# Filler matmuls in the tensor engine's idle stretches, with the head-square sums and the MLP-gate spread redistributed among weight units

A Trainium2 kernel in raw Bass, reviewed for correctness before it was run.

## The reference

~~~python
import math
import jax, jax.numpy as jnp
from jax import lax
import numpy as np
D_MODEL = 2048
BATCH = 1
SEQ = 512
DEPTH = 1
GRID_W = 64
ROPE_THETA = 10000.0
Q_BLOCK = 128
EPS = 1e-6
HEAD_DIM = 128
HA = 8
HKV = 2
G_A = HA // HKV
HB = 8
QK_NOPE = 128
QK_ROPE = 64
V_DIM = 128
KV_RANK = 512
QK_B = QK_NOPE + QK_ROPE
W_QA = HA * HEAD_DIM
W_KA = HKV * HEAD_DIM
W_VA = HKV * HEAD_DIM
W_QB = HB * QK_B
W_CKV = KV_RANK
W_KPE = QK_ROPE
W_IN = W_QA + W_KA + W_VA + W_QB + W_CKV + W_KPE
MIX_A = HA * HEAD_DIM
MIX_B = HB * V_DIM
MIX_W = MIX_A + MIX_B
D_FF = 4 * D_MODEL
N_MOD = 6
kernel_name = "hybrid_gqa_mla_axialrope_block"
def rms_norm(x, g):
    xf = x.astype(jnp.float32)
    y = xf * lax.rsqrt(jnp.mean(xf * xf, axis=-1, keepdims=True) + EPS)
    return (y * g.astype(jnp.float32)).astype(x.dtype)
def rope_tables_2d(seq_len, dim):
    rows = seq_len // GRID_W
    r, cl = jnp.meshgrid(jnp.arange(rows), jnp.arange(GRID_W), indexing="ij")
    row = r.reshape(-1).astype(jnp.float32)
    col = cl.reshape(-1).astype(jnp.float32)
    half = dim // 2
    inv = ROPE_THETA ** (-jnp.arange(0, half, 2, dtype=jnp.float32) / half)
    ang_r = row[:, None] * inv[None, :]
    ang_c = col[:, None] * inv[None, :]
    ang = jnp.concatenate([ang_r, ang_r, ang_c, ang_c], axis=-1)
    return jnp.cos(ang), jnp.sin(ang)
def _rotate_half(v):
    h = v.shape[-1] // 2
    return jnp.concatenate([-v[..., h:], v[..., :h]], axis=-1)
def apply_rope_2d(x, cos, sin):
    half = x.shape[-1] // 2
    rot = jnp.concatenate([_rotate_half(x[..., :half]), _rotate_half(x[..., half:])], axis=-1)
    return (x.astype(jnp.float32) * cos + rot.astype(jnp.float32) * sin).astype(x.dtype)
def gqa_blocked(q, k, v):
    B, _, _, S, D = q.shape
    scale = 1.0 / math.sqrt(D)
    def block(i):
        qb = lax.dynamic_slice_in_dim(q, i * Q_BLOCK, Q_BLOCK, axis=3)
        s = jnp.einsum("bkgqd,bksd->bkgqs", qb, k).astype(jnp.float32) * scale
        p = jax.nn.softmax(s, axis=-1).astype(v.dtype)
        return jnp.einsum("bkgqs,bksd->bkgqd", p, v)
    o = lax.map(block, jnp.arange(S // Q_BLOCK))
    o = jnp.transpose(o, (1, 0, 4, 2, 3, 5))
    return o.reshape(B, S, HA * D)
def mla_blocked(q_nope, q_pe, k_nope, k_pe, v):
    B, H, S, _ = q_nope.shape
    scale = 1.0 / math.sqrt(QK_B)
    def block(i):
        qn = lax.dynamic_slice_in_dim(q_nope, i * Q_BLOCK, Q_BLOCK, axis=2)
        qp = lax.dynamic_slice_in_dim(q_pe, i * Q_BLOCK, Q_BLOCK, axis=2)
        s = (jnp.einsum("bhqd,bhsd->bhqs", qn, k_nope)
             + jnp.einsum("bhqr,bsr->bhqs", qp, k_pe)).astype(jnp.float32) * scale
        p = jax.nn.softmax(s, axis=-1).astype(v.dtype)
        return jnp.einsum("bhqs,bhsd->bhqd", p, v)
    o = lax.map(block, jnp.arange(S // Q_BLOCK))
    o = jnp.transpose(o, (1, 0, 3, 2, 4))
    return o.reshape(B, S, H * V_DIM)
def setup_inputs(seed: int = 0) -> dict:
    key = jax.random.key(seed)
    ks = jax.random.split(key, 20)
    f = jnp.float32
    def w(k, shape, fan_in):
        return jax.random.normal(k, shape, f) * (fan_in ** -0.5)
    def gain(k, shape):
        return 1.0 + 0.05 * jax.random.normal(k, shape, f)
    L = DEPTH
    return {
        "x": jax.random.normal(ks[0], (BATCH, SEQ, D_MODEL), f),
        "c": jax.random.normal(ks[1], (BATCH, D_MODEL), f),
        "w_ada": w(ks[2], (L, D_MODEL, N_MOD * D_MODEL), D_MODEL),
        "b_ada": 0.02 * jax.random.normal(ks[3], (L, N_MOD * D_MODEL), f),
        "g_pre_attn": gain(ks[4], (L, D_MODEL)),
        "w_in": w(ks[5], (L, D_MODEL, W_IN), D_MODEL),
        "g_q_a": gain(ks[6], (L, HEAD_DIM)),
        "g_k_a": gain(ks[7], (L, HEAD_DIM)),
        "g_ckv": gain(ks[8], (L, KV_RANK)),
        "w_kv_b": w(ks[9], (L, KV_RANK, HB * (QK_NOPE + V_DIM)), KV_RANK),
        "g_out_a": gain(ks[10], (L, MIX_A)),
        "g_out_b": gain(ks[11], (L, MIX_B)),
        "w_out": w(ks[12], (L, MIX_W, D_MODEL), MIX_W),
        "g_post_attn": gain(ks[13], (L, D_MODEL)),
        "g_pre_mlp": gain(ks[14], (L, D_MODEL)),
        "w_mlp_in": w(ks[15], (L, D_MODEL, D_FF), D_MODEL),
        "w_mlp_out": w(ks[16], (L, D_FF, D_MODEL), D_FF),
        "g_post_mlp": gain(ks[17], (L, D_MODEL)),
    }
def reference(x, c, w_ada, b_ada, g_pre_attn, w_in, g_q_a, g_k_a, g_ckv, w_kv_b,
              g_out_a, g_out_b, w_out, g_post_attn, g_pre_mlp, w_mlp_in, w_mlp_out,
              g_post_mlp):
    B, S, _ = x.shape
    cos_a, sin_a = rope_tables_2d(S, HEAD_DIM)
    cos_b, sin_b = rope_tables_2d(S, QK_ROPE)
    c_act = jax.nn.silu(c)
    offs = np.cumsum([0, W_QA, W_KA, W_VA, W_QB, W_CKV, W_KPE])
    for l in range(DEPTH):
        mod = c_act @ w_ada[l] + b_ada[l]
        sh_a, sc_a, gt_a, sh_m, sc_m, gt_m = [m[:, None, :] for m in jnp.split(mod, N_MOD, axis=-1)]
        h = rms_norm(x, g_pre_attn[l]) * (1.0 + sc_a) + sh_a
        proj = h @ w_in[l]
        q_a, k_a, v_a, q_b, ckv, k_pe = [proj[..., offs[i]:offs[i + 1]] for i in range(6)]
        q_a = rms_norm(q_a.reshape(B, S, HA, HEAD_DIM), g_q_a[l]).transpose(0, 2, 1, 3)
        k_a = rms_norm(k_a.reshape(B, S, HKV, HEAD_DIM), g_k_a[l]).transpose(0, 2, 1, 3)
        v_a = v_a.reshape(B, S, HKV, HEAD_DIM).transpose(0, 2, 1, 3)
        q_a = apply_rope_2d(q_a, cos_a, sin_a).reshape(B, HKV, G_A, S, HEAD_DIM)
        k_a = apply_rope_2d(k_a, cos_a, sin_a)
        o_a = gqa_blocked(q_a, k_a, v_a)
        q_b = q_b.reshape(B, S, HB, QK_B).transpose(0, 2, 1, 3)
        q_nope = q_b[..., :QK_NOPE]
        q_pe = apply_rope_2d(q_b[..., QK_NOPE:], cos_b, sin_b)
        kv = rms_norm(ckv, g_ckv[l]) @ w_kv_b[l]
        kv = kv.reshape(B, S, HB, QK_NOPE + V_DIM).transpose(0, 2, 1, 3)
        k_nope, v_b = kv[..., :QK_NOPE], kv[..., QK_NOPE:]
        k_pe = apply_rope_2d(k_pe, cos_b, sin_b)
        o_b = mla_blocked(q_nope, q_pe, k_nope, k_pe, v_b)
        o = jnp.concatenate([rms_norm(o_a, g_out_a[l]), rms_norm(o_b, g_out_b[l])], axis=-1)
        o = o @ w_out[l]
        x = x + gt_a * rms_norm(o, g_post_attn[l])
        h = rms_norm(x, g_pre_mlp[l]) * (1.0 + sc_m) + sh_m
        y = jnp.square(jax.nn.relu(h @ w_mlp_in[l])) @ w_mlp_out[l]
        x = x + gt_m * rms_norm(y, g_post_mlp[l])
    return x
_drawn_inputs = setup_inputs
def setup_inputs(seed=0):
    import zlib
    import numpy as np
    out = dict(_drawn_inputs(seed))
    spreads = {}
    factors = {'g_pre_attn': 7.518,
     'g_q_a': 8.0,
     'g_k_a': 8.0,
     'g_ckv': 3.505,
     'g_out_a': 3.224,
     'g_out_b': 3.352}
    for name, (base, spread) in spreads.items():
        noise = np.random.default_rng([zlib.crc32(name.encode()), seed]).standard_normal(out[name].shape)
        drawn = base * np.exp(spread * noise) if base else spread * noise
        out[name] = __import__('jax').numpy.asarray(drawn.astype(out[name].dtype))
    for name, factor in factors.items():
        out[name] = (out[name] * factor).astype(out[name].dtype)
    return out
~~~

## The kernel before

This version passed the check below.

Parts that the change does not touch are left out, as marked.

~~~python
import math
from contextlib import ExitStack
import numpy as np
import concourse.bass as bass
from concourse import mybir
F32, F32R = mybir.dt.float32, mybir.dt.float32r
ACT, ALU, AX = mybir.ActivationFunctionType, mybir.AluOpType, mybir.AxisListType
P = 128
T = 512
NT = T // P
D = 2048
KD = D // P
COLS = 512
NB = D // COLS
QROWS = 2
RING = 4
HEADS = 8
RANK = 512
KR = RANK // P
ROPE_B = 64
D_FF = 4 * D
GROUPS = 8
FCH = D_FF // GROUPS // P
EPS = 1e-6
SCALE_A = 1.0 / math.sqrt(128)
SCALE_B = 1.0 / math.sqrt(128 + ROPE_B)
SH_A, SC_A, GT_A, SH_M, SC_M, GT_M = [i * D for i in range(6)]
UNITS_D = KD // QROWS
X_BANKS = 4
TURN_BANK = (4, 5, 7, 4)
START_RING, PROJ_RING = 2 * RING, 6
HALF = 2 * COLS
QH = 7
MODS = 2 * NB
# ... lines 35 to 50 left out
PROJ_RAW = phase_raw(MODS) + 3
PROJ_W = start_n(MODS, 0)
PROJ_BLOCKS = 4
# ... lines 54 to 57 left out
KV_RAW = proj_raw(PROJ_BLOCKS + 1, 0)
KV_W = PROJ_W + PROJ_BLOCKS * UNITS_D
KV_UNITS = 8
OUT_RAW = KV_RAW + 2 * KV_UNITS
OUT_W = KV_W + KV_UNITS
OUT_RAW_N, OUT_W_N = 2 * UNITS_D + 4, UNITS_D
MLP_RAW = OUT_RAW + NB * OUT_RAW_N
MLP_W = OUT_W + NB * OUT_W_N
UP_UNITS = 2 * UNITS_D
MLP_N = UP_UNITS
GATE_AFTER = (6, 8, 14, 15)
GATE_N = len(GATE_AFTER)
MLP_RAW_N = MLP_N + GATE_N
MLP_RAW_FIRST = MLP_RAW - MLP_RAW_N + MLP_N + 2 * GATE_N
MLP_RAW_LAST = MLP_RAW_FIRST + MLP_RAW_N * (GROUPS - 1)
MLP_RAW_END = MLP_RAW_LAST + MLP_N
FIRST_AFTER = {3: [1], 7: [2, 3], 11: [4, 5]}
FIRST_SPLIT = 6
PAIRS = FCH // 2
HALF_T = T // 2
SLOTS = 7
DN_W = MLP_W + MLP_N * GROUPS
DN_UNITS = 2 * SLOTS
PRODUCTS = (("11", 0), ("12", 1), ("11", 2), ("22", 3), ("e", 4), ("21", 6), ("21", 5))
LAST = GROUPS - 1
LAST_W = DN_W + 2 * DN_UNITS * LAST
LAST_UNITS = NB * PAIRS
LAST_RING = 8
# ... lines 86 to 117 left out
def build(nc, a, out, x1_dram, y_dram):
    with ExitStack() as ctx:
        sem = lambda name: ctx.enter_context(nc.semaphore(name))
        base, KB = 16512, 1024
        room = ctx.enter_context(nc.sbuf_tensor("room", [P, 53000], F32))
# ... lines 123 to 219 left out
        psum = ctx.enter_context(nc.psum_tensor("bank", [P, 8, COLS], F32))
# ... lines 221 to 277 left out
        Q_B = 1536
        q_cols = lambda h: slice(Q_B + 192 * h, Q_B + 192 * h + P)
        PROJ = [3072, 0, 512, 1024, "rot"]
        TURNS = [4, 4, 4, 2, 4]
        STATS = {1: 1, 2: 4, 3: 4, 4: 2}
        TURNS_SUM = [int(np.sum(TURNS[:b])) for b in range(len(TURNS) + 1)]
# ... lines 284 to 293 left out
        O_ORDER = [*range(KD // 2, KD), *range(KD // 2)]
        out_rows = lambda j: (j + UNITS_D // 2) % UNITS_D
        def at_out(n, j):
            r = 3 * j if j < 4 else 2 * j + 4
            if isinstance(n, int):
# ... lines 299 to 339 left out
        def _(sp):
# ... lines 341 to 460 left out
            for k in (2, 3, 4):
                values(0, k)
            sp.wait_ge(y_ready, GROUPS * PAIRS)
            values(0, 6)
            sp.wait_ge(y_saved, 16 * GROUPS * PAIRS)
            values(0, 5)
            weights(0, 1, "11")
            def dn_loads(g, np, behind=True):
                def free(n):
                    return lambda: wait_dn(sp, dn_lo, g, np, DN_UNITS, n)
# ... lines 471 to 514 left out
            for t in range(NT):
                for first, blocks in ((0, 2), (2, 2)) if t < NT - 1 else ((0, 2), (2, 1), (3, 1)):
                    sp.wait_ge(out_ready, 4 * t + first + blocks)
                    cols = slice(first * COLS, (first + blocks) * COLS)
                    sp.dma_start(out_d[t][:, cols], x1_back[t][:, cols]).then_inc(out_saved, 16)
# ... lines 520 to 540 left out
        def _(act):
# ... lines 542 to 618 left out
            for c in range(NB + 1, MODS):
# ... lines 620 to 627 left out
                if c == NB + 1:
# ... lines 629 to 633 left out
                    act.dma_start(g_k[:], a["g_k_a"].partition_broadcast(P)[:, 0, :]).then_inc(tab_landed, 16)
            def copy_out(b, s=None, tiles=None):
                s = s or sets[b % 2]
                if b == 0:
# ... lines 638 to 650 left out
                else:
                    for t in range(NT):
                        if tiles and t < NT - 1:
                            act.wait_ge(tiles, t + 1)
                        elif tiles:
                            act.wait_ge(w_used, KV_W + 8)
# ... lines 657 to 673 left out
            for b in range(1, PROJ_BLOCKS + 1):
                for j in range(UNITS_D):
# ... lines 676 to 692 left out
                    if j == 5 and b == 1:
                        act.wait_ge(rstd_ready, 1)
                        for t in range(NT):
                            nc.scalar.activation(tok[:, t, :], sets[0][t][:], ACT.Copy, scale=rstd[:, t, 0:1]).then_inc(copied, 1)
                    if j == 7 and b == 1:
                        act.wait_ge(kr_sum, 1)
# ... lines 699 to 750 left out
            def head_squares(H):
                act.wait_ge(sq_ready, H - 1)
                nc.scalar.activation(sq[:], bank[6][:], ACT.Square).then_inc(o_done, 1)
            def turned_hi(t, H):
                act.wait_ge(p_turned, H * 4 + (t + 1))
                nc.scalar.activation(pt_hi[:, :, t * P:(t + 1) * P], bank[TURN_BANK[t]][:].rearrange("p (c n) -> p c n", c=NT), ACT.Copy).then_inc(pt_hi_done, 1)
            def o_high(i):
                k = O_ORDER[i]
                nc.scalar.activation(o_hi[:, k, :], q_o[:, k, :], ACT.Copy, scale=gains[:, 3 * KD + k:3 * KD + k + 1]).then_inc(o_hi_done, 1)
            def attend(cur, nxt):
                H = cur[2]
# ... lines 762 to 788 left out
            A = lambda h: (0, h, h)
            B = lambda h: (1, h, h + HEADS)
# ... lines 791 to 802 left out
            act.wait_ge(s_done, 4 * 2 * HEADS)
            act.wait_ge(o_done, 2 * HEADS - 1)
            for i in range(4, 7):
                o_high(i)
            act.wait_ge(pv_done, 2 * HEADS)
            head_out(2 * HEADS)
            head_squares(2 * HEADS)
            act.wait_ge(o_done, 2 * HEADS)
            for i in range(7, KD):
                o_high(i)
# ... lines 813 to 881 left out
            def relu_pair(g, f, pr):
                for m in range(2):
                    c = 2 * pr + m
                    if not isinstance(g, int) or g * FCH + 4 * f + c >= 2:
                        act.wait_ge(y_done, g * FCH + (4 * f + c - 1))
                    nc.scalar.activation(tmp_u[m][:], sets[f][c][:], ACT.Relu).then_inc(relu_done, 1)
            def pair_hi(g, f, pr):
                if isinstance(g, int) and g == LAST:
                    act.wait_ge(y_done, g * FCH + 4 * f + 2 * pr + 2)
                else:
                    act.wait_ge(y_mixed, pair_count(g, f, pr, 4, 4))
# ... lines 893 to 905 left out
                else:
                    pair_hi(g, f, 1)
            def mlp_group(g, first=False, last=False):
                for j in range(FIRST_SPLIT if first else 0, MLP_N):
                    r, w = at_mlp(g, j)
                    split_hi(r, w)
                    if 3 <= j < 6 and not first:
                        if j == 3:
                            act.wait_ge(w_used, w.count(1, 1 - 4))
                        after_up(g - 1, 1, j - 3)
                    if UNITS_D + 3 <= j < UNITS_D + 6:
                        if j == UNITS_D + 3:
                            act.wait_ge(w_used, w.count(1, 1 - 4))
                        after_up(g, 0, j - UNITS_D - 3)
                    if last and j == UNITS_D + 1:
                        act.wait_ge(gm_reduced, 1)
                        for n in range(NB):
                            nc.scalar.activation(gm_acc[:, n * COLS:(n + 1) * COLS], sets[1][n][:], ACT.Copy).then_inc(gm_copied, 1)
            def unit_hi(g, np, u):
                i, h = divmod(u, 2)
                w, blk = at_dn(g, np, u), PRODUCTS[i][0]
                act.wait_ge(w_used, w.count(1, 1 - RING))
                if i in (0, 3, 5):
                    wait_weights(act, g, np, blk)
                else:
                    wait_dn(act, w_mixed, g, np, 8, {1: 3, 2: 5, 4: 1, 6: 7}[i] + h)
                nc.scalar.activation(hi[w.slot()][:], weight(np, i, h)[:], ACT.Copy).then_inc(hi_ready, 1)
            def last_hi(j):
                w = At(LAST_W + j)
                act.wait_ge(w_used, w.count(1, 1 - RING))
                act.wait_ge(last_landed[j % LAST_RING], 16 * (j // LAST_RING + 1))
# ... lines 937 to 971 left out
        def _(dve):
# ... lines 973 to 979 left out
            def modulate(at, j, acc):
                wait_raw(dve, at)
                for q in range(QROWS):
# ... lines 983 to 991 left out
                    else:
                        own.step(ins)
            def modulate_wide(at, k, acc, first):
                wait_raw(dve, at)
                w = raw[at.slot()][:].rearrange("p q n -> p (q n)")
# ... lines 997 to 1075 left out
            def h_low(n):
                k = n % KD
                dve.wait_ge(h_hi_ready, n + 1)
                tt(h_lo[:, k, :], h_f32[k % 4][:], h_hi[:, k, :].bitcast(F32), ALU.subtract).then_inc(h_ready, 1)
            def x_scale(t):
                dve.wait_ge(x_sqrt, t + 1)
# ... lines 1082 to 1164 left out
            for b in range(1, PROJ_BLOCKS + 1):
                heads = {2: 4, 3: 4, 4: 2}.get(b)
                for j in range(UNITS_D):
                    at = raw_at(b, j)
                    split_lo(at, At(PROJ_W + UNITS_D * (b - 1) + j))
                    if j == 0 and b == 4:
                        dve.wait_ge(mod_reduced, MODS + 1)
                        nc.vector.tensor_copy(mod_m[:, 0:8], sets[0][0][:, 0:8]).then_inc(mod_read, 1)
                    if b < PROJ_BLOCKS:
                        modulate_wide(at.plus(1), UNITS_D * ((b - 1) % 2) + j, mod_acc[(b - 1) // 2][:], b % 2 == 1 and j == 0)
# ... lines 1175 to 1235 left out
            for j in range(KV_UNITS):
                split_lo(At(KV_RAW + 2 * j), At(KV_W + j))
                if j == 0:
                    dve.wait_ge(c_ready, KR)
                    dve.wait_ge(mod_reduced, MODS + 2)
                    nc.vector.tensor_copy(mod_m[:, 8:16], sets[1][0][:, 0:8])
                    ts(q_bias[:], sets[1][0][:, 8:8 + QH], SCALE_B, None, ALU.mult).then_inc(mod_read, 1)
                if j >= 4:
                    dve.wait_ge(copied, 4 * 4 + j - 3)
# ... lines 1245 to 1277 left out
            def row_max(t, H):
                dve.wait_ge(s_done, H * 4 + (t + 1))
                nc.vector.reduce_max(top[:, t:t + 1], bank[t][:], AX.X, negate=True).then_inc(nb_ready, 1)
            def invert(t, H):
                dve.wait_ge(exp_done, H * 4 + (t + 1))
# ... lines 1283 to 1288 left out
            def turned_lo(t, H):
                dve.wait_ge(pt_hi_done, H * 4 + (t + 1))
                tt(pt_lo[:, :, t * P:(t + 1) * P], bank[TURN_BANK[t]][:].rearrange("p (c n) -> p c n", c=NT),
                   pt_hi[:, :, t * P:(t + 1) * P].bitcast(F32), ALU.subtract).then_inc(pt_done, 1)
            def o_low(i):
                k = O_ORDER[i]
                dve.wait_ge(o_hi_done, i + 1)
                stt(o_lo[:, k, :], q_o[:, k, :], gains[:, 3 * KD + k:3 * KD + k + 1], o_hi[:, k, :].bitcast(F32), ALU.mult, ALU.subtract).then_inc(o_ready, 1)
            def out_low(j, q):
                r, w = at_out(0, j)
# ... lines 1299 to 1335 left out
            def attend(cur, nxt):
                H = cur[2]
# ... lines 1338 to 1361 left out
            A = lambda h: (0, h, h)
            B = lambda h: (1, h, h + HEADS)
# ... lines 1364 to 1387 left out
            tt(shf_m[:, 0:8], mod_m[:, KD:KD + 8], bias[:, SH_M // P:SH_M // P + 8], ALU.add)
            dve.wait_ge(sq_reduced, 1)
            own.step(ts(stat_v[:, 0:2, :], bank[7][:, 16:24].rearrange("p (g t) -> p g t", g=2), 1.0 / (HEADS * P), EPS, ALU.mult, ALU.add))
            dve.sem_inc(r_var, 1)
# ... lines 1392 to 1473 left out
            def mix_pair(g, f, pr):
# ... lines 1475 to 1477 left out
                for m in range(2):
                    c = 2 * pr + m
                    dve.wait_ge(relu_done, g * FCH + (4 * f + c + 1))
                    dst = y_mix[:, 6 * m:6 * m + 2, :].rearrange("p a n -> p (a n)")
                    stt(dst, sets[f][c][:], 0.0, tmp_u[m][:], ALU.max, ALU.mult).then_inc(y_done, 1)
                if isinstance(g, int) and g == LAST:
                    return
                dve.wait_ge(y_done, g * FCH + (4 * f + 2 * pr + 2))
                a21, a11, s1, s2, s4, s3, a22, a12 = (y_mix[:, k, :] for k in range(SLOTS + 1))
                tt(s1, a21, a22, ALU.add).then_inc(y_mixed, 1)
# ... lines 1488 to 1499 left out
            def after_up(g, f, step):
# ... lines 1501 to 1505 left out
                else:
                    pair_lo(g, f, 1)
            def mlp_group(g, first=False):
                for j in range(FIRST_SPLIT if first else 0, MLP_N):
                    r, w = at_mlp(g, j)
# ... lines 1511 to 1520 left out
            mlp_group(GROUPS - 1)
            def dn_group(g, np, first=False, after=lambda u: None):
                def unit_lo(u):
                    i, h = divmod(u, 2)
# ... lines 1525 to 1579 left out
            def evict(g, np, i):
# ... lines 1581 to 1584 left out
                if isinstance(g, int) and g == 0:
                    if np == 0 and i == SLOTS - 2:
                        dve.wait_ge(y_saved, 16 * GROUPS * PAIRS)
                    ins = nc.vector.tensor_copy(dst, psum[:, b:b + 2, :])
                else:
# ... lines 1590 to 1613 left out
            def last_tile_sum(t):
# ... lines 1615 to 1617 left out
                dve.wait_ge(last_evicted, 2 * (NB - 1) + t + 1)
                tt(z_last[:, t, :], y, gm_acc[:, (NB - 1) * COLS:NB * COLS], ALU.mult).then_inc(z_ready, 1)
            def last_tile_out(t):
                dve.wait_ge(y_sq, NT * (NB - 1) + t + 1)
# ... lines 1622 to 1638 left out
            FOLDS = ((2, 0), (3, 1), (4, 2), (3, 2), (1, 4), (6, 4), (5, 0))
# ... lines 1640 to 1651 left out
                    if j == 7:
                        dve.wait_ge(folded, len(FOLDS))
                    last_evict((j - 7) // PAIRS)
                if j == 11:
                    gate(0)
                if j == 14:
                    gate(1)
            for t in range(NT):
                last_tile_sum(t)
                if t == 0:
                    gate(NB - 2)
                last_tile_out(t)
        @block.tensor
        def _(pe):
            mm = nc.tensor.matmul
            def unit_tokens(w, acc, act_hi, act_lo, k0, first, last, tiles=None, only=range(NT), behind_first=None):
                s = w.slot()
                for t in only:
                    if t and tiles:
                        ins.then_inc(tiles, 1)
                    if t == 1 and behind_first:
                        behind_first()
                    for q in range(QROWS):
                        k = k0 + q
                        xh, xl = act_hi[:, k, t * P:(t + 1) * P], act_lo[:, k, t * P:(t + 1) * P]
                        mm(acc[t][:], xh, hi[s][:, q, :], start=first and q == 0, stop=False)
                        mm(acc[t][:], xh, lo[s][:, q, :], start=False, stop=False)
                        ins = mm(acc[t][:], xl, hi[s][:, q, :], start=False, stop=last and q == QROWS - 1)
                if t == NT - 1:
                    ins.then_inc(w_used, 1)
            def unit_columns(w, acc, act_hi, act_lo, k0, first, last):
                s = w.slot()
                for n in range(4):
                    for q in range(QROWS):
                        k = k0 + q
                        wh, wl = hi[s][:, q, n * P:(n + 1) * P], lo[s][:, q, n * P:(n + 1) * P]
                        mm(acc[n][:], wh, act_hi[:, k, :], start=first and q == 0, stop=False)
                        mm(acc[n][:], wh, act_lo[:, k, :], start=False, stop=False)
                        ins = mm(acc[n][:], wl, act_hi[:, k, :], start=False, stop=last and q == QROWS - 1)
                ins.then_inc(w_used, 1)
            pe.wait_ge(const_landed, 16)
            pe.wait_ge(vec_landed, 16 * 7)
            width = 3 * KD + 2 * HEADS + KR
            nc.tensor.transpose(bank[4][:, 0:width], vec_rows[0:width, 0, :], ident[0:width, 0:width]).then_inc(vec_turned, 1)
            nc.tensor.transpose(bank[5][:, 0:6 * KD], vec_rows[0:6 * KD, 1, :], ident[0:6 * KD, 0:6 * KD]).then_inc(vec_turned, 1)
            def turn_x(t):
# ... lines 1698 to 1743 left out
            def rotary_unit(cb):
# ... lines 1745 to 1747 left out
                for kk in range(4):
                    k = 4 * cb + kk
                    for m in range(2):
                        wh, wl = (x[s][:].rearrange("p q n -> p (q n)")[:, m * COLS + kk * P:m * COLS + (kk + 1) * P] for x in (hi, lo))
                        mm(bank[4 + m][:], wh, h_hi[:, k, :], start=k == 0, stop=False)
                        mm(bank[4 + m][:], wh, h_lo[:, k, :], start=False, stop=False)
                        ins = mm(bank[4 + m][:], wl, h_hi[:, k, :], start=False, stop=k == KD - 1)
                ins.then_inc(w_used, 1)
            pe.wait_ge(vec_ready, 2)
            pe.wait_ge(ones_ready, 1)
            tile_after = {1: 0, 2: 1, 3: 2, 5: 3}
            for u in range(UNITS_D):
                sum_row(u)
                if u in tile_after:
                    pe.wait_ge(x_normed, tile_after[u] + 1)
                    turn_x(tile_after[u])
            pe.wait_ge(mod_summed, 1)
            for j in range(4):
                ins = mm(bank[4 + j][:, 0:1], sum_at(0, 0)[:, j * P:(j + 1) * P], ones[:, 0:1], start=False, stop=True)
            ins.then_inc(mod_reduced, 1)
            pe.wait_ge(x_t_ready, KD)
            head_unit(0, 0)
            head_unit(0, 1)
            head_unit(0, 2, halfway=1)
            head_unit(0, 3)
            for cb in range(1, NB):
                head_unit(cb, 0)
                head_unit(cb, 1)
                reduce_start(cb + 1)
                head_unit(cb, 2)
                head_unit(cb, 3)
            for cb in range(NB):
                if cb == 0:
                    pe.wait_ge(heads_out, 4)
                latent_unit(cb, 0)
                latent_unit(cb, 1)
# ... lines 1784 to 1802 left out
            for b in range(1, PROJ_BLOCKS + 1):
                for j in range(UNITS_D):
# ... lines 1805 to 1818 left out
                    if j == 4 and b == 1:
                        pe.wait_ge(tab_landed, 16 * 6)
                        pe.wait_ge(c_sq, 4)
                        pe.wait_ge(copied, 4)
                        mm(bank[0][:], rot[:], tmp[0][:], start=True, stop=True).then_inc(kr_turned, 1)
                    if j == 4 and b == 3:
                        pe.wait_ge(mod_summed, MODS + 1)
# ... lines 1826 to 1865 left out
            def scores(grp, h, H, t, at):
# ... lines 1867 to 1877 left out
                if grp:
                    both = qr_stack[:, at // 2 % 2, at % 2, t * P:(t + 1) * P]
                    mm(bank[t][:], both, kr_hi[:], start=False, stop=False)
                    ins = mm(bank[t][:], both, kr_lo[:, at % 2, :], start=False, stop=True)
                ins.then_inc(s_done, 1)
            def turn_probs(t, H):
                if t < 2:
                    pe.wait_ge(p_act_ready, H * 2 + (t + 1))
                else:
                    pe.wait_ge(p_dve_ready, H * 2 + (t - 1))
                behind = {0: 0, 1: -2, 2: -1, 3: 1}[t]
                if not isinstance(H, int):
                    pe.wait_ge(pt_done, H * 4 + behind)
                elif H * 4 + behind > 0:
                    pe.wait_ge(pt_done, H * 4 + behind)
                for c in range(NT):
                    ins = nc.tensor.transpose(bank[TURN_BANK[t]][:, c * P:(c + 1) * P], prob[:, t, c * P:(c + 1) * P], ident[:])
                ins.then_inc(p_turned, 1)
            def wait_out(n, j):
                pe.wait_ge(raw_used, at_out(n, j)[0].count(1, 1))
                pe.wait_ge(o_ready, 2 * j + 2)
                if j == 0:
                    pe.wait_ge(comb_ready, n)
                if j == 4:
                    pe.wait_ge(z_done, n * 4)
                    pe.wait_ge(r_ready, 1)
            def out_unit(n, j, only=range(NT)):
                unit_tokens(at_out(n, j)[1], sets[j // 4], o_hi, o_lo, QROWS * out_rows(j), j % 4 == 0, j % 4 == 3, only=only)
            def attend(H, nxt, values, values_n):
                if H == 0:
                    pe.wait_ge(exp_done, 1)
                    scores(*nxt[0:3], 0, nxt[3])
                    pe.wait_ge(copied, 4 * 8 + 1)
                turn_probs(0, H)
                if H == 0:
                    pe.wait_ge(copied, 4 * 8 + 2)
                turn_probs(1, H)
                if H and nxt:
                    scores(*nxt[0:3], 0, nxt[3])
                if H == 0:
                    pe.wait_ge(copied, 4 * 9)
                if nxt is None:
                    pe.wait_ge(exp_done, 4 * 2 * HEADS)
                    wait_out(0, 0)
                    out_unit(0, 0, only=(0, 1))
                turn_probs(2, H)
                if H == 0:
                    pe.wait_ge(mod_summed, MODS + 3)
                    for n in range(8):
                        ins = mm(bank[6][:, n:n + 1], mod_acc[2][:, n * P:(n + 1) * P], ones[:, 0:1], start=True, stop=True)
                    ins.then_inc(mod_reduced, 1)
                turn_probs(3, H)
# ... lines 1930 to 1932 left out
                else:
                    out_unit(0, 0, only=(2, 3))
                pe.wait_ge(pt_done, H * 4 + 4)
                if H < HEADS:
                    pe.wait_ge(v_ready, values_n)
                else:
                    pe.wait_ge(v_staged, values_n)
                if H == 0:
                    pe.wait_ge(mod_read, MODS + 3)
                pe.wait_ge(o_done, H)
                vh, vl = values
                for c in range(NT):
                    v = slice(c * P, (c + 1) * P)
                    mm(bank[6][:], vh[:, v], pt_hi[:, c, :], start=c == 0, stop=False)
                    mm(bank[6][:], vh[:, v], pt_lo[:, c, :], start=False, stop=False)
                    ins = mm(bank[6][:], vl[:, v], pt_hi[:, c, :], start=False, stop=c == NT - 1)
                ins.then_inc(pv_done, 1)
            for t in range(NT):
                scores(0, 0, 0, t, 0)
            latent_out(8, 1, sets[1])
            vg0 = stage["v"]
            for h in range(HEADS - 1):
                attend(h, (0, h + 1, h + 1, h + 1), *((vg0, 1) if h < HEADS // 2 else (vg1, 2)))
            attend(HEADS - 1, (1, 0, HEADS, 0), vg1, 2)
            for h in range(HEADS - 1):
                attend(h + HEADS, (1, h + 1, h + 1 + HEADS, h + 1), stage["v"], h + 1)
            attend(2 * HEADS - 1, None, stage["v"], HEADS)
            def sum_squares():
                pe.wait_ge(sq_ready, 2 * HEADS - 1)
                pe.wait_ge(pt_done, 4 * 2 * HEADS)
                pe.wait_ge(o_done, 2 * HEADS)
                for g in range(2):
                    for t in range(NT):
                        c = 16 + 4 * g + t
                        tile = slice(t * P, (t + 1) * P)
                        ins = mm(bank[7][:, c:c + 1], sq_sum[:, g, tile], ones[:, 0:1], start=True, stop=g == 0)
                        if g:
                            ins = mm(bank[7][:, c:c + 1], sq[:, tile], ones[:, 0:1], start=False, stop=True)
                ins.then_inc(sq_reduced, 1)
            def spread_ga(n):
                pe.wait_ge(a_out, n * 4 + 4)
                pe.wait_ge(ga_summed, n + 1)
                src = ga_acc[:, bass.ds(n & 1, 1), :].rearrange("p a n -> p (a n)") if not isinstance(n, int) else ga_acc[:, n & 1, :]
                mm(bank[0][:], ones[:], src, start=True, stop=True).then_inc(ga_reduced, 1)
            def out_block(n, first=False):
                for j in range(1 if first else 0, UNITS_D):
                    wait_out(n, j)
                    out_unit(n, j)
                    if j == 1 and first:
                        sum_squares()
                    if j == 6:
                        spread_ga(n)
            out_block(0, first=True)
            with pe.Fori(1, NB - 1) as n:
                out_block(n)
            for j in range(4):
                wait_out(NB - 1, j)
                out_unit(NB - 1, j)
            for t in range(NT):
                for j in range(4, 8):
                    if t == 0:
                        wait_out(NB - 1, j)
                    s = at_out(NB - 1, j)[1].slot()
                    for q in range(QROWS):
                        k = QROWS * out_rows(j) + q
                        xh, xl = o_hi[:, k, t * P:(t + 1) * P], o_lo[:, k, t * P:(t + 1) * P]
                        mm(bank[4 + t][:], xh, hi[s][:, q, :], start=j == 4 and q == 0, stop=False)
                        mm(bank[4 + t][:], xh, lo[s][:, q, :], start=False, stop=False)
                        ins = mm(bank[4 + t][:], xl, hi[s][:, q, :], start=False, stop=j == 7 and q == QROWS - 1)
                    if t == NT - 1:
                        ins.then_inc(w_used, 1)
                    elif j == 7:
                        ins.then_inc(b_tile, 1)
                if t == 0:
                    spread_ga(NB - 1)
                    pe.wait_ge(mod_summed, MODS + 4)
                    for n in range(8):
                        ins = mm(bank[1][:, n:n + 1], mod_acc[3][:, n * P:(n + 1) * P], ones[:, 0:1], start=True, stop=True)
                    ins.then_inc(mod_reduced, 1)
            pe.wait_ge(comb_ready, NB)
            pe.wait_ge(mod_read, MODS + 4)
            def turn_x1(k, t, out_bank):
                return nc.tensor.transpose(out_bank[:, t * P:(t + 1) * P], z_tok[:, t, k * P:(k + 1) * P], ident[:])
            pe.wait_ge(b_sum, 4 * NB)
            for t in range(NT):
                pe.wait_ge(xn_ready, t + 1)
                for k in range(4):
                    ins = turn_x1(k, t, bank[4 + k])
                    if t == NT - 1:
                        ins.then_inc(xn_turned, 1)
            pe.wait_ge(row_done, 4 * NB)
            def first_columns():
                w = at_mlp(0, 0)[1]
                s = w.slot()
                pe.wait_ge(raw_used, at_mlp(0, 0)[0].count(1, 1))
                pe.wait_ge(h2_hi_done, 1)
                for n in range(4):
                    mm(bank[n][:], hi[s][:, 0, n * P:(n + 1) * P], h2_hi[:, 0, :], start=True, stop=False)
                    mm(bank[n][:], lo[s][:, 0, n * P:(n + 1) * P], h2_hi[:, 0, :], start=False, stop=False)
                pe.wait_ge(h2_ready, 1)
                for n in range(4):
                    mm(bank[n][:], hi[s][:, 0, n * P:(n + 1) * P], h2_lo[:, 0, :], start=False, stop=False)
                pe.wait_ge(h2_ready, 2)
                for n in range(4):
                    wh, wl = hi[s][:, 1, n * P:(n + 1) * P], lo[s][:, 1, n * P:(n + 1) * P]
                    mm(bank[n][:], wh, h2_hi[:, 1, :], start=False, stop=False)
# ... lines 2039 to 2041 left out
            def up_block(g, f, before=lambda j: None, rest=range(UNITS_D)):
                for j in rest:
# ... lines 2044 to 2046 left out
                    if j == 0 and not (isinstance(g, int) and g == 0):
                        pe.wait_ge(y_done, g * FCH + (4 * f - 4))
                    unit_columns(w, sets[f], h2_hi, h2_lo, QROWS * j, j == 0, j == UNITS_D - 1)
            def dn_products(g, np):
                for i in range(SLOTS):
# ... lines 2052 to 2056 left out
                    for h in range(2):
# ... lines 2058 to 2060 left out
                        for m in range(2):
                            for q in range(QROWS):
                                j = 2 * h + q
                                yh, yl = (y_use[k][:, j, x, m * P:(m + 1) * P] for x in range(2))
                                mm(bank[b + m][:], yh, hi[s][:, q, :], start=j == 0, stop=False)
                                mm(bank[b + m][:], yh, lo[s][:, q, :], start=False, stop=False)
# ... lines 2067 to 2070 left out
                    pe.wait_ge(h2_ready, 2 * j + 2)
                    pe.wait_ge(xn_rest, NT)
                    for k in range(2 * j + 2, 2 * j + 6):
                        for t in range(NT):
                            ins = turn_x1(k, t, bank[4 + k % 4])
                        ins.then_inc(xn_turned, 1)
                pe.wait_ge(h2_ready, 2 * j + 2)
            first_columns()
            up_block(0, 0, before_first, range(1, UNITS_D))
            pe.wait_ge(h2_ready, KD)
            up_block(0, 1)
            with pe.Fori(1, GROUPS - 1) as g:
                up_block(g, 0)
                up_block(g, 1)
            def spread_gm(j):
                if j == UNITS_D - 2:
                    pe.wait_ge(y_done, (GROUPS - 1) * FCH)
                    for n in range(NB):
                        ins = mm(sets[1][n][:], ones[:], gm_acc[:, n * COLS:(n + 1) * COLS], start=True, stop=True)
                    ins.then_inc(gm_reduced, 1)
            up_block(GROUPS - 1, 0, spread_gm)
            pe.wait_ge(gm_copied, NB)
            up_block(GROUPS - 1, 1)
            dn_products(0, 0)
            pe.wait_ge(y_done, GROUPS * FCH)
            dn_products(0, 1)
            with pe.Fori(1, LAST) as g:
                for np in range(2):
                    dn_products(g, np)
            def last_products(n, j, t):
                s = At(LAST_W + n * PAIRS + j).slot()
                b = 4 * (1 - n % 2) + t
                for q in range(QROWS):
                    yh, yl = (y_use[2 * q + t // 2][:, j, x, (t % 2) * P:(t % 2 + 1) * P] for x in range(2))
                    mm(bank[b][:], yh, hi[s][:, q, :], start=j == 0 and q == 0, stop=False)
                    mm(bank[b][:], yh, lo[s][:, q, :], start=False, stop=False)
                    ins = mm(bank[b][:], yl, hi[s][:, q, :], start=False, stop=j == PAIRS - 1 and q == QROWS - 1)
                return ins
            for k in range(4):
                pe.wait_ge(y_landed[k], 16 * GROUPS)
            for n in range(NB - 1):
                pe.wait_ge(*((evicted, 2 * SLOTS * LAST - 2), (evicted, 2 * SLOTS * LAST), (last_evicted, 2))[n])
                for j in range(PAIRS):
                    pe.wait_ge(dn_lo, 2 * DN_UNITS * LAST + n * PAIRS + j + 1)
                    for t in range(NT):
                        ins = last_products(n, j, t)
                    ins.then_inc(w_used, 1)
            pe.wait_ge(last_evicted, 4)
            for t in range(NT):
                for j in range(PAIRS):
                    if t == 0:
                        pe.wait_ge(dn_lo, 2 * DN_UNITS * LAST + (NB - 1) * PAIRS + j + 1)
                    ins = last_products(NB - 1, j, t)
                ins.then_inc(last_tile, 1)
        @block.gpsimd
        def _(pool):
            own = Chain(pool, pool_own)
            tt = nc.gpsimd.tensor_tensor
            nc.gpsimd.memset(ones[:], 1.0).then_inc(ones_ready, 1)
            pool.wait_ge(ones_ready, 1)
            pool.wait_ge(heads_out, HEADS)
            own.step(nc.gpsimd.memset(kr_lo[64:128, 0, :].bitcast(F32), 0.0))
            own.step(nc.gpsimd.memset(kr_lo[0:64, 1, :].bitcast(F32), 0.0))
            def add_squares(H, grp):
                pool.wait_ge(o_done, H + 1)
                if not (isinstance(H, int) and H == 0):
                    pool.wait_ge(sq_ready, H)
                tt(sq_sum[:, grp, :], sq_sum[:, grp, :], sq[:], ALU.add).then_inc(sq_ready, 1)
            cp = nc.gpsimd.tensor_copy
            flat = lambda x: x.rearrange("p a n -> p (a n)")
            def stage_q(grp, h, H):
                pool.wait_ge(s_done, H * 4 - 4)
                if grp:
                    pool.wait_ge(bias_added, QH)
# ... lines 2145 to 2185 left out
            for t in range(1, NT):
                pool.dma_start(x_res[:, t, :], x_d[t]).then_inc(res_landed, 16)
            pool.wait_ge(sq_reduced, 1)
            pool.dma_start(x_res[:, 0, :], x_d[0]).then_inc(res_landed, 16)
            for n in range(NB):
# ... lines 2191 to 2220 left out
def kernel(**inputs):
# ... lines 2222 to 2226 left out
    aps = {name: nc.dram_tensor("in_" + name, v.shape, F32, kind="ExternalInput").ap() for name, v in arrays.items()}
    out = nc.dram_tensor("out", (1, T, D), F32, kind="ExternalOutput").ap()
    x1_dram = nc.dram_tensor("x1_dram", (T, D), F32, kind="Internal").ap()
    y_dram = nc.dram_tensor("y_dram", (GROUPS, SLOTS, P, PAIRS, T), F32, kind="Internal").ap()
# ... lines 2231 to 2233 left out
def tables():
    f = np.float32
    row, col = (np.arange(T) // 64).astype(f), (np.arange(T) % 64).astype(f)
    def angles(dim):
# ... lines 2238 to 2241 left out
        sign = np.tile(np.repeat(np.array([-1, 1], f), dim // 4), 2)
# ... lines 2243 to 2252 left out
~~~

## The change

The change aims to keep the PE clock from dropping in the places where the tensor engine waits for other engines. It issues throwaway fp32r matmuls into a PSUM bank whose next real accumulation restarts it. It also spreads the small `sum_squares` matmuls over the tiles of output unit 2. The four `spread_gm` matmuls become one per up-projection unit, each waiting only for its own bank. A Pool memset gives the first filler a defined operand.

~~~diff
--- before.py
+++ after.py
@@ -917,9 +917,9 @@
                         if j == UNITS_D + 3:
                             act.wait_ge(w_used, w.count(1, 1 - 4))
                         after_up(g, 0, j - UNITS_D - 3)
                     if last and j == UNITS_D + 1:
-                        act.wait_ge(gm_reduced, 1)
+                        act.wait_ge(gm_reduced, NB)
                         for n in range(NB):
                             nc.scalar.activation(gm_acc[:, n * COLS:(n + 1) * COLS], sets[1][n][:], ACT.Copy).then_inc(gm_copied, 1)
             def unit_hi(g, np, u):
                 i, h = divmod(u, 2)
@@ -1663,9 +1663,12 @@
                 last_tile_out(t)
         @block.tensor
         def _(pe):
             mm = nc.tensor.matmul
-            def unit_tokens(w, acc, act_hi, act_lo, k0, first, last, tiles=None, only=range(NT), behind_first=None):
+            def keep_busy(n, out_bank, held, moving):
+                for _ in range(n):
+                    mm(out_bank, held, moving, start=True, stop=True)
+            def unit_tokens(w, acc, act_hi, act_lo, k0, first, last, tiles=None, only=range(NT), behind_first=None, behind=None):
                 s = w.slot()
                 for t in only:
                     if t and tiles:
                         ins.then_inc(tiles, 1)
@@ -1676,10 +1679,14 @@
                         xh, xl = act_hi[:, k, t * P:(t + 1) * P], act_lo[:, k, t * P:(t + 1) * P]
                         mm(acc[t][:], xh, hi[s][:, q, :], start=first and q == 0, stop=False)
                         mm(acc[t][:], xh, lo[s][:, q, :], start=False, stop=False)
                         ins = mm(acc[t][:], xl, hi[s][:, q, :], start=False, stop=last and q == QROWS - 1)
+                    if behind and t < NT - 1:
+                        behind(t)
                 if t == NT - 1:
                     ins.then_inc(w_used, 1)
+                    if behind:
+                        behind(t)
             def unit_columns(w, acc, act_hi, act_lo, k0, first, last):
                 s = w.slot()
                 for n in range(4):
                     for q in range(QROWS):
@@ -1764,8 +1771,9 @@
             pe.wait_ge(mod_summed, 1)
             for j in range(4):
                 ins = mm(bank[4 + j][:, 0:1], sum_at(0, 0)[:, j * P:(j + 1) * P], ones[:, 0:1], start=False, stop=True)
             ins.then_inc(mod_reduced, 1)
+            keep_busy(7, bank[0][:], h_lo[:, KD - 1, 0:P], h_lo[:, KD - 1, :])
             pe.wait_ge(x_t_ready, KD)
             head_unit(0, 0)
             head_unit(0, 1)
             head_unit(0, 2, halfway=1)
@@ -1900,10 +1908,10 @@
                     pe.wait_ge(comb_ready, n)
                 if j == 4:
                     pe.wait_ge(z_done, n * 4)
                     pe.wait_ge(r_ready, 1)
-            def out_unit(n, j, only=range(NT)):
-                unit_tokens(at_out(n, j)[1], sets[j // 4], o_hi, o_lo, QROWS * out_rows(j), j % 4 == 0, j % 4 == 3, only=only)
+            def out_unit(n, j, only=range(NT), behind=None):
+                unit_tokens(at_out(n, j)[1], sets[j // 4], o_hi, o_lo, QROWS * out_rows(j), j % 4 == 0, j % 4 == 3, only=only, behind=behind)
             def attend(H, nxt, values, values_n):
                 if H == 0:
                     pe.wait_ge(exp_done, 1)
                     scores(*nxt[0:3], 0, nxt[3])
@@ -1956,31 +1964,30 @@
             attend(HEADS - 1, (1, 0, HEADS, 0), vg1, 2)
             for h in range(HEADS - 1):
                 attend(h + HEADS, (1, h + 1, h + 1 + HEADS, h + 1), stage["v"], h + 1)
             attend(2 * HEADS - 1, None, stage["v"], HEADS)
-            def sum_squares():
-                pe.wait_ge(sq_ready, 2 * HEADS - 1)
-                pe.wait_ge(pt_done, 4 * 2 * HEADS)
-                pe.wait_ge(o_done, 2 * HEADS)
+            def sum_squares(t):
+                if t == 0:
+                    pe.wait_ge(sq_ready, 2 * HEADS - 1)
+                    pe.wait_ge(pt_done, 4 * 2 * HEADS)
+                    pe.wait_ge(o_done, 2 * HEADS)
                 for g in range(2):
-                    for t in range(NT):
-                        c = 16 + 4 * g + t
-                        tile = slice(t * P, (t + 1) * P)
-                        ins = mm(bank[7][:, c:c + 1], sq_sum[:, g, tile], ones[:, 0:1], start=True, stop=g == 0)
-                        if g:
-                            ins = mm(bank[7][:, c:c + 1], sq[:, tile], ones[:, 0:1], start=False, stop=True)
-                ins.then_inc(sq_reduced, 1)
+                    c = 16 + 4 * g + t
+                    tile = slice(t * P, (t + 1) * P)
+                    ins = mm(bank[7][:, c:c + 1], sq_sum[:, g, tile], ones[:, 0:1], start=True, stop=g == 0)
+                    if g:
+                        ins = mm(bank[7][:, c:c + 1], sq[:, tile], ones[:, 0:1], start=False, stop=True)
+                if t == NT - 1:
+                    ins.then_inc(sq_reduced, 1)
             def spread_ga(n):
                 pe.wait_ge(a_out, n * 4 + 4)
                 pe.wait_ge(ga_summed, n + 1)
                 src = ga_acc[:, bass.ds(n & 1, 1), :].rearrange("p a n -> p (a n)") if not isinstance(n, int) else ga_acc[:, n & 1, :]
                 mm(bank[0][:], ones[:], src, start=True, stop=True).then_inc(ga_reduced, 1)
             def out_block(n, first=False):
                 for j in range(1 if first else 0, UNITS_D):
                     wait_out(n, j)
-                    out_unit(n, j)
-                    if j == 1 and first:
-                        sum_squares()
+                    out_unit(n, j, behind=sum_squares if j == 2 and first else None)
                     if j == 6:
                         spread_ga(n)
             out_block(0, first=True)
             with pe.Fori(1, NB - 1) as n:
@@ -2012,15 +2019,19 @@
             pe.wait_ge(comb_ready, NB)
             pe.wait_ge(mod_read, MODS + 4)
             def turn_x1(k, t, out_bank):
                 return nc.tensor.transpose(out_bank[:, t * P:(t + 1) * P], z_tok[:, t, k * P:(k + 1) * P], ident[:])
+            keep_busy(4, bank[0][:], o_hi[:, KD - 1, 0:P], o_hi[:, KD - 1, :])
             pe.wait_ge(b_sum, 4 * NB)
             for t in range(NT):
+                if t == NT - 1:
+                    keep_busy(17, bank[0][:], o_hi[:, KD - 1, 0:P], o_hi[:, KD - 1, :])
                 pe.wait_ge(xn_ready, t + 1)
                 for k in range(4):
                     ins = turn_x1(k, t, bank[4 + k])
                     if t == NT - 1:
                         ins.then_inc(xn_turned, 1)
+            keep_busy(4, bank[0][:], o_hi[:, KD - 1, 0:P], o_hi[:, KD - 1, :])
             pe.wait_ge(row_done, 4 * NB)
             def first_columns():
                 w = at_mlp(0, 0)[1]
                 s = w.slot()
@@ -2082,17 +2093,17 @@
             with pe.Fori(1, GROUPS - 1) as g:
                 up_block(g, 0)
                 up_block(g, 1)
             def spread_gm(j):
-                if j == UNITS_D - 2:
-                    pe.wait_ge(y_done, (GROUPS - 1) * FCH)
-                    for n in range(NB):
-                        ins = mm(sets[1][n][:], ones[:], gm_acc[:, n * COLS:(n + 1) * COLS], start=True, stop=True)
-                    ins.then_inc(gm_reduced, 1)
+                if j >= UNITS_D - NB:
+                    n = j - (UNITS_D - NB)
+                    pe.wait_ge(y_done, (GROUPS - 1) * FCH - NB + n + 1)
+                    mm(sets[1][n][:], ones[:], gm_acc[:, n * COLS:(n + 1) * COLS], start=True, stop=True).then_inc(gm_reduced, 1)
             up_block(GROUPS - 1, 0, spread_gm)
             pe.wait_ge(gm_copied, NB)
             up_block(GROUPS - 1, 1)
             dn_products(0, 0)
+            keep_busy(11, bank[6][:], y_use[0][:, 0, 0, 0:P], y_use[0][:, 0, :, :].rearrange("p x n -> p (x n)"))
             pe.wait_ge(y_done, GROUPS * FCH)
             dn_products(0, 1)
             with pe.Fori(1, LAST) as g:
                 for np in range(2):
@@ -2125,8 +2136,9 @@
         @block.gpsimd
         def _(pool):
             own = Chain(pool, pool_own)
             tt = nc.gpsimd.tensor_tensor
+            nc.gpsimd.memset(h_lo[:, KD - 1, :].bitcast(F32), 1.0)
             nc.gpsimd.memset(ones[:], 1.0).then_inc(ones_ready, 1)
             pool.wait_ge(ones_ready, 1)
             pool.wait_ge(heads_out, HEADS)
             own.step(nc.gpsimd.memset(kr_lo[64:128, 0, :].bitcast(F32), 0.0))
~~~

## The check

The check is the build for the chip, then a run in the instruction-level simulator with its race detector on. The run must end, and the outputs must be finite and agree with the reference within bounds. The ways it can end:

A. it passes
B. a data race: two accesses to the same memory (SBUF, PSUM or DRAM) that nothing orders, a PSUM bank conflict among them
C. a semaphore race: a wait that different increments can meet, or an increment or clear that is not ordered with a wait and can change what the wait sees
D. deadlock or hang: instructions wait on each other for ever, whether the build finds the cycle, the simulator stops, or the run times out
E. NaN or inf turns up in an output or on the way
F. wrong values: finite, but they differ from the reference by more than the check allows
G. a read of memory that was never written or still holds another tile's data, or an access out of bounds
H. the build refuses the kernel: no space, an operand or instruction that the hardware rules do not allow, or a check of the builder such as low-precision accumulation
I. the chip stops the program with an error

## The review, before the run

**`spread_gm`.** `FCH` is 8, so the waits at j = 4..7 are `y_done` >= 53, 54, 55, 56. Group 6, f=1, chunk n makes the count 6*8+4+n+1 = 53+n, so each wait frees exactly `sets[1][n]`. ACT's read of that bank precedes the increment, because `mix_pair` waits on `relu_done`.
- `gm_acc`: the raw-count constants give 8 gate units in the first group, 4 in each of the next six and none in the last, 32 in all. They precede group 6's f=1 mixing in DVE order, so 53 already covers them.
- `gm_reduced` now gets 4 increments and ACT waits for `NB` = 4 before overwriting `gm_acc`. PE reaches j=7 without anything ACT does after its j=9 wait. `gm_copied` still guards the banks before f=1.

**`sum_squares`.** Each column of `bank[7]` is opened and closed without interleaving. The tile matmuls between calls go to banks 0-3 (`sets[0]`), so a `start=True` clear in bank 7 harms no open sum. The PSUM page says that clear covers the whole bank, but finished columns keep their data.
- Bank 7 is next written at j=4, behind `r_ready`, as before.
- `sq_reduced` is still incremented once, at t=3.
- Deadlock risk: PE now needs unit 2 (`o_ready` >= 6 and its `raw_used` count) before `sq_reduced`. DVE must therefore have done `o_low(4)`, `o_low(5)` and that unit's split before `dve.wait_ge(sq_reduced, 1)`. ACT does `o_high(4..6)` before the last head, which fits. The DVE lines are not shown.

**Start filler.** `h_lo[:, KD - 1, :]` is written by Pool just before `ones`, whose `ones_ready` PE awaits. Completion in engine order covers the earlier memset, in the way DVE's single `mod_read` increment covers a preceding copy. The later DVE write of k=15 needs later modulation reductions from PE, so it follows the fillers. The values are finite: each result is 128.

The bank is the doubtful part. `bank[0]` appears to be one of the four transposition banks, and the filler stands before `pe.wait_ge(x_t_ready, KD)`. The last tile's eviction must be ordered by `mod_summed` instead. That holds if DVE evicts before summing. If ACT evicts, nothing shown orders it. This place deserves the least trust.

**Fillers before the MLP.** `bank[0]` was last used by `spread_ga(NB - 1)`, and `comb_ready` >= `NB` precedes the first filler. Transposes use banks 4-7. `row_done` is awaited only afterwards. The row sums should already feed `xn_ready`, so the third filler is probably ordered. The first is safe only if the row work does not use bank 0.

The operand `o_hi[:, KD - 1, :]` was fully written for the output product. If `h2` shares its space, slice 15 would be written last, after further PE transposes.

**Filler in the down projection.** `bank[6]` is `sets[1][2]`, and the filler precedes `pe.wait_ge(y_done, GROUPS * FCH)`. `dn_products(0, 0)` itself should stay out of banks 6-7. PE's waits for evictions should then already follow the last mixing pairs in DVE order. If product 3 of the first pass used banks 6-7, its eviction would have to be ordered before the filler. `y_use[0]` has landed and is still needed by np=1, so it is not being overwritten. The rearranged moving operand is a contiguous 2*256 = 512 columns.

**Build and numerics.** Every filler is 128x128 by 128x512 into one bank with `start=True, stop=True`, a legal shape by the Tensor engine page. The next real accumulation in each bank restarts with `start=True`, so it does not depend on filler data. The bitcast memset has a precedent in `kr_lo`.

The remaining doubts are ordering of banks in unseen lines. The counts that can be worked out are right, and the chosen banks and slices fit a consistent plan.

Chances: A 51%, B 31%, C 2%, D 7%, E 1%, F 2%, G 4%, H 1%, I 1%.

Forecast: A

## The result

The version failed with a data race.

~~~text
PsumBankConflict: PSUM bank conflict (core 0): PE WRITE(bank) and the earlier Activation READ(bank) both use PSUM bank 0, partitions 0-31, and nothing orders them: the earlier instruction is Activation instruction #22 and engine PE is only synchronized with Activation instructions through #21. Two engines may not access one 2048-byte PSUM bank within the same 32-partition quadrant at the same time, reads included and whether or not their bytes overlap (here partitions 0-127 on Activation and 0-127 on PE): the bank is one single-ported RAM per partition and the hardware does not arbitrate. On trn2 the NEFF runs to completion and NRT reports TRAINIUM_NC_ERROR_TYPE_PSUM_COLLISION (NRT_EXEC_COMPLETED_WITH_ERR, code 1004), a colliding read can return corrupted data and a colliding Activation or DVE write is mostly dropped; measured for every pairing of a PE write, an Activation read or write and a DVE read or write in one block, clean across quadrants and across banks. Order the two with a semaphore wait, or put them on different banks. (neuron-cc's scheduler fences such pairs, in a pass concourse does not run; Tile serializes the accesses to each PSUM bank.)
Prior Instruction I-1376 : ACT Activation wait:S[x_turned]>=13 out=[dt.float32@x_t_112_set+6528:[[8192, 128], [512, 4], [1, 128]]] in=[dt.float32@bank_set:[[4096, 128], [1, 512]], 0, 1, 0] func=ActivationFunctionType.Copy  update:S[x_t_ready]++1
Current Instruction I-6379 :  PE Matmult out=[dt.float32@bank_set:[[4096, 128], [1, 512]]] in=[dt.float32r@h_lo_95_set+7680:[[8192, 128], [1, 512]], dt.float32r@h_lo_95_set+7680:[[8192, 128], [1, 128]]] start_tensor_calc=True stop_tensor_calc=True tile_size=(128, 128) tile_position=(0, 0) 
~~~

## The repair

A later version passed the same check. Against the failing version:

~~~diff
--- before.py
+++ after.py
@@ -1766,20 +1766,20 @@
             for u in range(UNITS_D):
                 sum_row(u)
                 if u in tile_after:
                     pe.wait_ge(x_normed, tile_after[u] + 1)
                     turn_x(tile_after[u])
             pe.wait_ge(mod_summed, 1)
             for j in range(4):
                 ins = mm(bank[4 + j][:, 0:1], sum_at(0, 0)[:, j * P:(j + 1) * P], ones[:, 0:1], start=False, stop=True)
             ins.then_inc(mod_reduced, 1)
+            pe.wait_ge(x_t_ready, KD)
             keep_busy(7, bank[0][:], h_lo[:, KD - 1, 0:P], h_lo[:, KD - 1, :])
-            pe.wait_ge(x_t_ready, KD)
             head_unit(0, 0)
             head_unit(0, 1)
             head_unit(0, 2, halfway=1)
             head_unit(0, 3)
             for cb in range(1, NB):
                 head_unit(cb, 0)
                 head_unit(cb, 1)
                 reduce_start(cb + 1)
                 head_unit(cb, 2)
~~~

## Why

**The fault.** The change puts this line directly in front of the wait that guards the bank it writes:

`keep_busy(7, bank[0][:], h_lo[:, KD - 1, 0:P], h_lo[:, KD - 1, :])`
`pe.wait_ge(x_t_ready, KD)`

Bank 0 is one of the banks into which PE transposes `x`. The message shows the other party. ACT instruction I-1376 waits for `x_turned` >= 13, reads the whole 512 columns of bank 0, writes `x_t`, and then increments `x_t_ready`. In the old version PE met `x_t_ready` >= 16 (`KD` = 2048/128) before `head_unit(0, 0)`. The fillers are new PE writes on the wrong side of that wait.

**Which eviction.** The output starts at element 6528 of an 8192-element row. 6528 = 12·512 + 384, so with 512-wide slices it covers slices 12 to 15 at token tile 3. There are 16 slices times 4 tiles, or 64 blocks, and four blocks fill one bank. That makes 16 evictions, which matches the wait for `KD`. If each of them increments `x_t_ready` once, as this one does, the wait demands every eviction, this one included.

**Order of events.**
1. In PE's code, `tile_after` turns tile 3 at u = 5.
2. PE then runs `sum_row(6)` and `sum_row(7)`, waits for `mod_summed` >= 1, and issues four one-column matmuls into banks 4 to 7.
3. It then issues the fillers into bank 0. The operand at `h_lo` offset 7680 = 15·512 is slice `KD - 1`, so the tool's matmul is one of these seven fillers.

No wait among the printed lines of this stretch covers the tile 3 eviction. The tool confirms that no wait in the left-out lines does either: PE is "only synchronized with Activation instructions through #21", and the read is #22.

Two things can go wrong. PE and ACT can use the bank at the same time. Or a filler with `start=True` can overwrite the transposed `x` before ACT has copied it. Both filler operands are slices of the block that Pool set to 1.0, so each filler result is 128.

**The repair.** It moves one line, `pe.wait_ge(x_t_ready, KD)`, above the fillers. Every bank 0 eviction then completes before the first filler write. This cures the fault with a real semaphore order and does not merely silence the check. `head_unit` still follows the same wait.

The repair changes nothing else. The other fillers, the split `sum_squares`, the per-unit `spread_gm`, the new `gm_reduced` count and the Pool memset are all as in the failing version, and the repaired version passed. None of them is a cause.

**What the evidence does not settle.**
- It does not show how PE came to be synchronized through #21. A bank-reuse wait inside `turn_x` would fit, but those lines are left out.
- It does not show whether the filler would have overtaken the read in time. The checker reports missing order, not corrupted values.
- It does not show whether the fillers still serve their purpose. They no longer run during the wait for `x_t_ready`; no timing is shown.

## On a chip

Yes, it could. By the Trainium skill's PSUM page, a TensorE write that meets a ScalarE read in one bank and quadrant raises `PSUM_COLLISION`, the run ends with status 1004, and the reader mostly gets wrong data. By the code, a filler that lands wholly before the read would leave 128 in place of transposed `x`; how often the timing would allow either is not shown.

## The review in hindsight

The review found the right place and called it the least trusted, yet forecast A with B at 31%. The step that went wrong is "The last tile's eviction must be ordered by `mod_summed` instead. That holds if DVE evicts before summing." This made safety rest on a condition it had not closed, and it said itself that "If ACT evicts, nothing shown orders it." It then concluded that "the chosen banks and slices fit a consistent plan".

The eviction code and the body of `turn_x` are left out, so the evicting engine could not be read, and no blame falls there.

The printed lines still weighed the other way. `pe.wait_ge(x_t_ready, KD)` was the guard in the passing version, and its 16 matches 64 blocks at four to a bank. The change put writes in front of it. Nothing printed ties `mod_summed`, which PE awaits before reducing `sum_at(0, 0)`, to the emptying of bank 0. The open doubt should have moved the forecast to B.

## What to carry to other kernels

A filler matmul whose result is thrown away is still a PSUM write: like any other writer, it must be ordered after the other engines' earlier accesses to its bank within the same 32-partition quadrants. When work is inserted into an idle stretch just before a wait, ask whether that wait is what frees the buffer the new work uses. Do not let another semaphore stand in for it unless its increment is shown to come after the last access to that buffer has completed.
